# A change to a kernel

A Trainium2 kernel in Tile for eight cores. Each change is traced through the code before it is run; then its result is given, and at the end why.

## The inputs

From the reference program:

~~~python
D_MODEL = 1024
BATCH = 1
SEQ = 1024
DEPTH = 1
HEAD_DIM = 64
ATT_HEADS = 8
ATT_WIDTH = ATT_HEADS * HEAD_DIM
RWKV_HEADS = 8
RWKV_WIDTH = RWKV_HEADS * HEAD_DIM
MIX_WIDTH = ATT_WIDTH + RWKV_WIDTH
D_FF = 2816
N_DIRS = 2
DECAY_LORA = 64
ICLR_LORA = 64
GATE_LORA = 128
DILATED_PATTERNS = ((128, 1), (512, 4), (2048, 16))
ROPE_THETA = 10000.0
NORM_EPS = 1e-6
GN_EPS = 64e-5
ATT_IN = 3 * ATT_WIDTH
RWKV_IN = 3 * RWKV_WIDTH + N_DIRS * DECAY_LORA + N_DIRS * ICLR_LORA + GATE_LORA
IN_WIDTH = ATT_IN + RWKV_IN
kernel_name = "hymba_rwkv7_dilated_macaron_block"
_drawn_inputs = setup_float32
def setup_float32(seed: int = 0) -> dict:
    key = jax.random.key(0)
    keys = iter(jax.random.split(key, 40))
    def rnd(shape, scale):
        return scale * jax.random.normal(next(keys), (DEPTH,) + shape, jnp.float32)
    def gain(shape):
        return 1.0 + rnd(shape, 0.05)
    def unif(shape, lo, hi):
        return jax.random.uniform(next(keys), (DEPTH,) + shape, jnp.float32, lo, hi)
    x = jax.random.normal(next(keys), (BATCH, SEQ, D_MODEL), jnp.float32)
    return {
        "x": x,
        "ffn1_pre_g": gain((D_MODEL,)),
        "ffn1_w_gate": rnd((D_MODEL, D_FF), D_MODEL ** -0.5),
        "ffn1_w_up": rnd((D_MODEL, D_FF), D_MODEL ** -0.5),
        "ffn1_w_down": rnd((D_FF, D_MODEL), D_FF ** -0.5),
        "ffn1_post_g": gain((D_MODEL,)),
        "mix_pre_g": gain((D_MODEL,)),
        "w_in": rnd((D_MODEL, IN_WIDTH), D_MODEL ** -0.5),
        "rwkv_mu_prev": unif((RWKV_IN,), 0.0, 0.5),
        "rwkv_mu_next": unif((RWKV_IN,), 0.0, 0.5),
        "rwkv_w0": unif((N_DIRS, RWKV_WIDTH), -4.0, 1.0),
        "rwkv_w2": rnd((N_DIRS, DECAY_LORA, RWKV_WIDTH), 0.5 * DECAY_LORA ** -0.5),
        "rwkv_a0": rnd((N_DIRS, RWKV_WIDTH), 0.3),
        "rwkv_a2": rnd((N_DIRS, ICLR_LORA, RWKV_WIDTH), 0.5 * ICLR_LORA ** -0.5),
        "rwkv_g2": rnd((GATE_LORA, RWKV_WIDTH), GATE_LORA ** -0.5),
        "rwkv_k_k": 0.85 + rnd((RWKV_WIDTH,), 0.05),
        "rwkv_k_a": gain((RWKV_WIDTH,)),
        "rwkv_r_k": rnd((RWKV_HEADS, HEAD_DIM), 0.1),
        "rwkv_lnx_w": gain((RWKV_WIDTH,)),
        "rwkv_lnx_b": rnd((RWKV_WIDTH,), 0.02),
        "attn_out_g": gain((ATT_WIDTH,)),
        "w_out": rnd((MIX_WIDTH, D_MODEL), MIX_WIDTH ** -0.5),
        "mix_post_g": gain((D_MODEL,)),
        "ffn2_pre_g": gain((D_MODEL,)),
        "ffn2_w_gate": rnd((D_MODEL, D_FF), D_MODEL ** -0.5),
        "ffn2_w_up": rnd((D_MODEL, D_FF), D_MODEL ** -0.5),
        "ffn2_w_down": rnd((D_FF, D_MODEL), D_FF ** -0.5),
        "ffn2_post_g": gain((D_MODEL,)),
    }
def setup_float32(seed=0):
    import zlib
    import numpy as np
    out = dict(_drawn_inputs(seed))
    spreads = {}
    factors = {'rwkv_w2': 4.219,
     'rwkv_k_k': 123.809,
     'rwkv_k_a': 2.857,
     'rwkv_lnx_w': 3.8,
     'rwkv_lnx_b': 23.374,
     'ffn2_post_g': 3.939,
     'attn_out_g': 3.042,
     'rwkv_r_k': 4.221}
    for name, (base, spread) in spreads.items():
        noise = np.random.default_rng([zlib.crc32(name.encode()), seed]).standard_normal(out[name].shape)
        drawn = base * np.exp(spread * noise) if base else spread * noise
        out[name] = __import__('jax').numpy.asarray(drawn.astype(out[name].dtype))
    for name, factor in factors.items():
        out[name] = (out[name] * factor).astype(out[name].dtype)
    return out
def setup_inputs():
    return {k: jnp.asarray(v).astype(jnp.bfloat16) for k, v in setup_float32(0).items()}
~~~

## The kernel

This version passes the check below. Parts that the changes do not touch are left out, as marked.

~~~python
import math
import ml_dtypes
import numpy as np
import concourse.bass as bass
from concourse import mybir
A = mybir.AluOpType
F = mybir.ActivationFunctionType
X = mybir.AxisListType.X
BF = mybir.dt.bfloat16
F32 = mybir.dt.float32
GRP = [list(range(8))]
D, FF, H, HD, S = 1024, 2816, 8, 64, 1024
ALL = ("core_a", "core_b", "hbm")
CW = math.exp(-0.5)
KAPPA = 1.194731830736173
def input_shard_spec():
    return {
        "x": (None, ("core_a", "core_b"), None),
        "ffn1_w_gate": (None, None, "hbm"),
        "ffn1_w_up": (None, None, "hbm"),
        "ffn1_w_down": (None, "hbm", None),
        "rwkv_w0": (None, None, ALL),
# ... lines 23 to 35 left out
    ident = np.eye(128)
# ... lines 37 to 48 left out
    tok = np.arange(8)[None, :] * 128 + p[:, None]
    ang = tok[:, :, None] * inv
    cos = np.concatenate([np.cos(ang)] * 2, 2)
    sin = np.concatenate([-np.sin(ang), np.sin(ang)], 2)
# ... lines 53 to 69 left out
def kernel(tc, ins, outs):
    nc = tc.nc
    PE, V, ACT, G, SP = nc.tensor, nc.vector, nc.scalar, nc.gpsimd, nc.sync
# ... lines 73 to 77 left out
    EARLY = off['cos'][0]
    from contextlib import ExitStack
    with ExitStack() as top:
        cp = top.enter_context(tc.sbuf_pool(name="cp", bufs=1))
        sp = top.enter_context(tc.sbuf_pool(name="sp", bufs=1))
# ... lines 83 to 86 left out
        xs2 = wp1.tile([128, 2, D], BF, name="xs2")
# ... lines 88 to 92 left out
        xs = xs2[:, 0, :]
        con = cp.tile([128, EARLY], BF, name="con")
        ACT.dma_start(out=con[:, 0:128], in_=cdram[:, 0:128])
        def C(k):
            a, b = off[k]
            return con[:, a:b] if b <= EARLY else con2[:, a - EARLY:b - EARLY]
        mhalf = cp.tile([128, 8], F32, name="mhalf")
        G.memset(mhalf[:], -0.5)
        def gcol(name, eng=SP):
            b = cp.tile([128, 8], BF, name=name + "_gb")
            eng.dma_start(out=b[:], in_=ins[name][0].rearrange("(k p) -> p k", p=128))
            return b
        def grow(name, n=D, pool=cp):
            t = pool.tile([128, n], BF, name=name + "_gr")
            SP.dma_start(out=t[:], in_=ins[name][0:1, :].broadcast_to([128, n]))
            return t
        gp1 = gcol("ffn1_pre_g", ACT)
        yall = cp.tile([128, 8, 128], BF, name="yall")
        SYNC = mybir.DependencyInfo(mybir.DependencyClass.Sync, mybir.DependencyReason.DATA)
        NOSYNC = mybir.DependencyInfo(mybir.DependencyClass.NoSync, mybir.DependencyReason.DATA)
        def after(d_, trig):
            tc.add_manual_dep(d_.ins, trig.ins.name, SYNC, reason="collective first")
        def gate(trig):
            g = sp.tile([1, 1], F32, name="gate_t", bufs=4)
            m = G.memset(g[:], 0.0)
            tc.add_manual_dep(m.ins, trig.ins.name, NOSYNC, reason="behind the send")
            return m
        def rstd_of(ss):
            v = sp.tile([128, 1], F32, name="rs_v", bufs=2)
            V.scalar_tensor_tensor(v[:], ss[:, 0:1], 1e-6, ss[:, 1:2], A.add, A.add)
            r = sp.tile([128, 1], F32, name="rs_r", bufs=2)
            G.tensor_tensor(r[:], v[:], mhalf[:, 0:1], A.pow)
            return r
        HH = [slice(0, 512), slice(512, 1024)]
        def sumsq(srcs):
            ss = sp.tile([128, 2], F32, name="ss", bufs=2)
            for i in range(2):
                junk = sp.tile([128, 512], BF, name="junk", bufs=2)
                ACT.activation(junk[:], srcs[i], F.Square, scale=1.0 / 32, accum_out=ss[:, i:i + 1])
            return ss
        def transpose_in(xn, gb, psum, tag):
            hT = []
            for i in range(2):
                pt = psum.tile([128, 4, 128], BF, name="ptr", tag=tag)
                for k in range(4):
                    PE.transpose(pt[:, k, :], xn[i][:, k * 128:(k + 1) * 128], C("ident"))
                t = sp.tile([128, 4, 128], BF, name=f"hT{i}")
                V.tensor_tensor(t[:], pt[:], gb[:, 4 * i:4 * i + 4].unsqueeze(2).broadcast_to([128, 4, 128]), A.mult)
                hT.append(t)
            return lambda k: hT[k // 4][:, k % 4, :]
        def postnorm(pf, gq, src, scale, dst):
            r = rstd_of(sumsq([p[:] for p in pf]))
            for i in range(2):
                t = sp.tile([128, 512], F32, name="pn_t", bufs=2)
                V.scalar_tensor_tensor(t[:], pf[i][:], r[:], gq[:, HH[i]], A.mult, A.mult)
                V.scalar_tensor_tensor(dst(i), t[:], scale, src[:, HH[i]], A.mult, A.add)
        wi = wip.tile([128, 8, 3456], BF, name="wi")
        F1 = [(0, 2), (2, 3), (5, 3), (8, 3)]
        src_g = ins["ffn1_w_gate"][0].rearrange("(k p) n -> p k n", p=128)
        src_u = ins["ffn1_w_up"][0].rearrange("(k p) n -> p k n", p=128)
        src_d = ins["ffn1_w_down"][0].rearrange("(c p) n -> p c n", p=128)
        wgu = []
        for i, (f0, nf) in enumerate(F1):
            t = wp1.tile([128, 2, 8, nf * 128], BF, name=f"wgu{i}")
            wgu.append(t)
        wd1 = wp1.tile([128, 11, D], BF, name="wd1")
        win = ins["w_in"][0].rearrange("(k p) n -> p k n", p=128)
        prow = cp.tile([16, 128], BF, name="prow")
        G.memset(prow[:], 0.0)
        wbd = cp.tile([128, 2, 128], BF, name="wbd")
        G.memset(wbd[:], 0.0)
        w0r = cp.tile([1, 128], BF, name="w0r")
        g2s = cp.tile([128, 64], BF, name="g2s")
        lnw, lnb, ago = (cp.tile([128, 64], BF, name=n_) for n_ in ("lnw", "lnb", "ago"))
        gpm, gp2 = cp.tile([128, 8], BF, name="gpm"), cp.tile([128, 8], BF, name="gp2")
        gq1 = wp1.tile([128, D], BF, name="gq1")
        on128, on64 = cp.tile([128, 128], BF, name="on128"), cp.tile([64, 1], BF, name="on64")
        on1 = cp.tile([1, 128], BF, name="on1")
        for t in (on128, on64, on1):
# ... lines 172 to 194 left out
        def load(o_, i_, n=2):
            d_ = SP.dma_start(out=o_, in_=i_)
            for _ in range(min(n, len(small))):
                a_, b_ = small.pop(0)
                SP.dma_start(out=a_, in_=b_)
            return d_
        def load_wi(a_, b_, g=None):
            d_ = load(wi[:, :, a_:b_], win[:, :, a_:b_], 3)
            if g is not None:
                after(d_, g)
        for i, (f0, nf) in enumerate(F1):
# ... lines 206 to 215 left out
        fall = [wp1.tile([128, 8, 512], BF, name=f"fall{i}") for i in range(2)]
        fmine = [wp1.tile([128, 512], BF, name=f"fmine{i}") for i in range(2)]
        h1 = sp.tile([128, D], F32, name="h1")
        with tc.psum_pool(name="f1a", bufs=1) as pfp, tc.psum_pool(name="f1b", bufs=4) as ps:
            hT2 = wp1.tile([128, 8, 2, 128], BF, name="hT2")
            for j in range(2):
                ss = sp.tile([128, 1], F32, name="ss1", bufs=2)
                junk = wp1.tile([128, D], BF, name="junk1", bufs=2)
# ... lines 224 to 228 left out
                r = sp.tile([128, 1], F32, name="rs_r", bufs=2)
                G.tensor_tensor(r[:], ss[:], mhalf[:, 0:1], A.pow)
                xn = wp1.tile([128, D], BF, name="xn1", bufs=2)
                V.tensor_scalar(xn[:], xs2[:, j, :], r[:], None, A.mult)
                pt = ps.tile([128, 8, 128], BF, name="ptr", tag="gu")
# ... lines 234 to 236 left out
            aT = wp1.tile([128, 11, 256], BF, name="aT1")
            for i, (f0, nf) in enumerate(F1):
                for j in range(nf):
                    gu = ps.tile([128, 2, 256], F32, name="gu")
# ... lines 241 to 244 left out
                    sl = wp1.tile([128, 256], BF, name="sl", bufs=2)
                    ACT.activation(sl[:], gu[:, 0], F.Silu)
                    V.tensor_tensor(aT[:, f0 + j, :], sl[:], gu[:, 1], A.mult)
            pf2 = [[pfp.tile([128, 512], F32, name=f"pf{j}{i}") for i in range(2)] for j in range(2)]
            def down(j, hh, last=True):
                for c in range(11):
                    PE.matmul(pf2[j][hh][:], aT[:, c, 128 * j:128 * j + 128],
                              wd1[:, c, hh * 512:(hh + 1) * 512], start=(c == 0), stop=(c == 10 and last))
# ... lines 253 to 271 left out
            pcp = ps.tile([128, 16], BF, name="pcp", tag="gu")
            PE.transpose(pcp[:], prow[:], con[0:16, 0:16])
            pcol, pcb, cen = cp.tile([128, 16], F32, name="pcol"), cp.tile([128, 16], BF, name="pcb"), cp.tile([128, 5], F32, name="cen")
# ... lines 275 to 280 left out
            omka = cp.tile([128, 1], F32, name="omka")
            G.tensor_scalar(omka[:], kac, -1.0, 1.0, A.mult, A.add)
            dum = sp.tile([1, 1], F32, name="dum")
            postnorm(pf2[0], gq1, xs, 0.5, lambda i: h1[:, HH[i]])
            ACT.activation(dum[:], h1[0:1, 0:1], F.Sigmoid)
        wps.close()
        exs = ExitStack()
        ex = exs.enter_context(tc.sbuf_pool(name="ex", bufs=1, reuse_waits="tile"))
        con2 = ex.tile([128, ncon - EARLY], BF, name="con2")
        mdt = ex.tile([8, 1024], BF, name="mdt")
        everyR = ex.tile([128, 8, 192], BF, name="everyR")
        everyA = ex.tile([128, 8, 196], BF, name="everyA")
        lall = ex.tile([128, 8, 3, 130], BF, name="lall")
        mineR = wip.tile([128, 8, 192], BF, name="mineR")
        mineA = wip.tile([128, 8, 196], BF, name="mineA")
        lm = wip.tile([128, 3, 130], BF, name="lm")
        lt_ = wip.tile([128, 384], BF, name="lt_")
        G.memset(lm[:], 0.0)
        qT, kT = ex.tile([128, 1024], BF, name="qT"), ex.tile([128, 1024], BF, name="kT")
# ... lines 300 to 303 left out
        HF = [slice(0, 64), slice(64, 128)]
        v3 = lambda ap: ap.rearrange("p (a b) -> p a b", b=128)
        c16 = lambda ap: ap.rearrange("p (c t) -> p c t", t=64)
        cs = lambda c: slice(64 * c, 64 * c + 64)
        hs = lambda h: slice(512 * h, 512 * h + 512)
        bc = lambda k, n: C(k).unsqueeze(1).broadcast_to([128, n, off[k][1] - off[k][0]])
        def E(name, shape=(128, 1024), dt=BF):
            return ex.tile(list(shape), dt, name=name, tag=dict(tmp="th", kka="kx", prod="sqk").get(name, name))
        with tc.psum_pool(name="zps", bufs=6) as zp, tc.psum_pool(name="zpt", bufs=1) as zpt:
            rz = rstd_of(sumsq([h1[:, HH[i]] for i in range(2)]))
            hb = [sp.tile([128, 512], BF, name=f"hb{i}") for i in range(2)]
            for i in range(2):
                ACT.activation(hb[i][:], h1[:, HH[i]], F.Copy)
            hT = transpose_in(hb, gpm, zp, "zt")
            def zcols(o, n):
                zt = zp.tile([128, 512], F32, name="zt")
                for k in range(8):
                    PE.matmul(zt[:, 0:n], hT(k), wi[:, k, o:o + n], start=(k == 0), stop=(k == 7))
                return zt
            zt = zcols(3072, 384)
            ACT.activation(lt_[:], zt[:, 0:384], F.Copy, scale=rz[:])
            zl = zpt.tile([128, 3, 128], BF, name="zl")
# ... lines 326 to 329 left out
            for l in range(3):
                V.scalar_tensor_tensor(lm[:, l, 2:130], zl[:, l, :], pcol[:, l:l + 1], lm[:, l, 2:130], A.mult, A.add)
                V.scalar_tensor_tensor(lm[:, l, 0:128], zl[:, l, :], pcol[:, 3 + l:4 + l], lm[:, l, 0:128], A.mult, A.add)
            def zout(o, dst, on_act):
                zt = zcols(o, 512)
                z3 = zt[:].rearrange("p (c d) -> p c d", d=64)
                if on_act:
                    ACT.activation(dst, z3, F.Copy, scale=rz[:])
                else:
                    V.tensor_scalar(dst, z3, rz[:], None, A.mult)
            with tc.collective(replica_groups=GRP, shared_outs=[everyR[:], lall[:], everyA[:]], sems=3) as cc:
# ... lines 341 to 357 left out
                ZU = lambda shape=(128, 512), dt=F32: zp.tile(list(shape), dt, name="zt")
# ... lines 359 to 371 left out
                for hh in range(2):
                    pl = ZU()
                    PE.matmul(pl[:], wbd[:, 1, :], lall[:, 4 * hh:4 * hh + 4, 1, 1:129], start=True, stop=True)
                    ACT.activation(aa[:, hs(hh)], pl[:], F.Sigmoid, bias=a0c)
                ACT.activation(v3(sgd[:]), lall[:, :, 2, 1:129], F.Sigmoid)
                zrk, zv = E("zrk", (128, 1026)), E("zv", (64, 1026))
                for t in (zrk, zv):
# ... lines 379 to 388 left out
                TAPS = ((0, 0), (2, 1), (1, 2))
# ... lines 390 to 404 left out
                for i in range(8):
                    PE.matmul(pss[:, i:i + 1], sqk[0:64, 128 * i:128 * i + 128], on64[:], start=True, stop=True)
                ssm = E("ssm", (128, 8), F32)
                V.tensor_scalar(ssm[:], pss[:], 1e-24, None, A.max)
                rdg = E("rdg", (128, 8, 128))
                rinv = []
                for hh in range(2):
                    q4 = slice(4 * hh, 4 * hh + 4)
                    G.tensor_tensor(ssm[:, q4], ssm[:, q4], mhalf[:, q4], A.pow)
                    V.tensor_tensor(rdg[:, q4], bc("ident", 4), ssm[:, q4].unsqueeze(2).broadcast_to([128, 4, 128]), A.mult)
                    pl = ZU()
                    PE.matmul(pl[:], on128[:], rdg[:, q4, :], start=True, stop=True)
                    rinv.append(pl)
                EI, Ei, EX = E("EI"), E("Ei"), E("EX")
                for q in range(4):
                    pl = ZU((128, 2, 2, 128))
                    for i in range(2):
                        for dd in range(2):
                            PE.matmul(pl[HF[dd], i].rearrange("p a b -> p (a b)"), sgw[:, 2 * q + i, HF[dd]], C("u%d" % dd), start=True, stop=True)
                    ACT.activation(v3(EX[:])[:, 2 * q:2 * q + 2], pl[:, :, 1], F.Exp, scale=-CW)
                    ACT.activation(v3(EI[:])[:, 2 * q:2 * q + 2], pl[:, :, 0], F.Exp, scale=-CW)
                    ACT.activation(v3(Ei[:])[:, 2 * q:2 * q + 2], pl[:, :, 0], F.Exp, scale=CW)
                DC = E("DC", (128, 16), F32)
                V.tensor_copy(DC[0:64], c16(EI[0:64])[:, :, 63])
                V.tensor_copy(DC[64:128], c16(EI[64:128])[:, :, 0])
                zout(512, mineA[:, :, 64:128], True)
                kk, kka, kd, tmp = E("kk"), E("kka"), E("kd"), E("tmp")
                AR = E("AR", (128, 16, 2, 64))
                be, ka = E("be"), E("ka")
                G.tensor_scalar(tmp[:], aa[:], kac, omka[:], A.mult, A.add)
                for hh in range(2):
# ... lines 436 to 446 left out
                trig = gate(cc.last_trigger)
                cc.wait_inc(r3, 16, acquire=[everyA[:]])
        wins.close()
        pre = top.enter_context(tc.sbuf_pool(name="pre", bufs=1, side="right", reuse_waits="tile"))
        G2 = [(0, 4), (4, 4), (8, 4), (12, 4), (16, 6)]
        s2g = ins["ffn2_w_gate"][0].rearrange("(k p) n -> p k n", p=128)
        s2u = ins["ffn2_w_up"][0].rearrange("(k p) n -> p k n", p=128)
        s2d = ins["ffn2_w_down"][0].rearrange("(c p) n -> p c n", p=128)
        gqm, gq2 = grow("mix_post_g", pool=pre), grow("ffn2_post_g", pool=pre)
        wo = pre.tile([128, 8, D], BF, name="wo_t")
        for s_ in range(2):
# ... lines 458 to 461 left out
        def load_gu(i, pool, trig):
            f0, nf = G2[i]
            t = pool.tile([128, 2, 8, nf * 128], BF, name=f"w2gu{i}")
            for u, sr in enumerate((s2g, s2u)):
                after(SP.dma_start(out=t[:, u], in_=sr[:, :, f0 * 128:(f0 + nf) * 128]), trig)
            w2.append(t)
        NPRE = 1
        for i in range(NPRE):
            load_gu(i, pre, trig)
        with ExitStack() as mx:
            bp = mx.enter_context(tc.sbuf_pool(name="bp", bufs=1, reuse_waits="tile"))
            pu = mx.enter_context(tc.psum_pool(name="pu", bufs=4))
            pa = mx.enter_context(tc.psum_pool(name="pa", bufs=2))
            py = mx.enter_context(tc.psum_pool(name="py", bufs=1))
            TAG = dict(
# ... lines 477 to 479 left out
            def B(name, shape=(128, 1024), dt=BF):
                t = TAG.get(name, name)
                return bp.tile(list(shape), dt, name=name, tag=t, bufs=2 if t in "XYR" else 1)
            def U(shape=(128, 512), dt=F32):
                return pu.tile(list(shape), dt, name="u", tag="u")
            def PA(shape=(128, 512), dt=F32):
                return pa.tile(list(shape), dt, name="pa", tag="pa")
            qk4 = everyA[:, :, 0:128].rearrange("p r (u f) -> p r u f", f=32)
            t1, t2 = B("t1"), B("t2")
            t1i = V.tensor_tensor(v3(t1[:]), everyA[:, :, 0:128], v3(C("cos")), A.mult)
            t24 = t2[:].rearrange("p (r u f) -> p r u f", u=4, f=32)
            sn4 = C("sin").rearrange("p (r u f) -> p r u f", u=4, f=32)
            for e in range(2):
                G.tensor_tensor(t24[:, :, e::2, :], qk4[:, :, 1 - e::2, :], sn4[:, :, e::2, :], A.mult)
            V.tensor_tensor(t1[:], t1[:], t2[:], A.add)
            for u, dst in enumerate((qT, kT)):
                pt = PA((64, 1024), BF)
                for i in range(8):
                    PE.transpose(pt[:, 128 * i:128 * i + 128], t1[:, 128 * i + 64 * u:128 * i + 64 * u + 64], C("ident"))
                if u:
                    ACT.activation(dst[0:64], pt[:], F.Copy)
                else:
                    V.tensor_copy(dst[0:64], pt[:])
            def mm(o, l, r, start=True, stop=True):
                PE.matmul(o, l, r, start=start, stop=stop)
            def each(fn, per, evac):
                nb = 512 // per
                for b in range(16 // nb):
                    pw = U((128, nb, per))
                    for c in range(nb):
                        for dd in range(2):
                            fn(pw[HF[dd], c, :], HF[dd], b * nb + c)
                    evac(pw, slice(b * nb, (b + 1) * nb))
# ... lines 513 to 515 left out
            P = B("P", (128, 8, 1024))
            max_todo = [(a_, b_) for a_ in range(8) for b_ in range(2)]
            exp_todo = list(max_todo)
            def att_max(n):
                for _ in range(n):
                    qt, hh = max_todo.pop(0)
                    s_ps = PA()
                    PE.matmul(s_ps[:], qT[:, 128 * qt:128 * qt + 128], kT[:, hs(hh)], start=True, stop=True)
                    y0 = o_b + 896 - 128 * qt + 512 * hh
                    V.tensor_tensor_reduce(junk2[:], s_ps[:], con2[:, y0:y0 + 512], 1.0, -1e30, A.add, A.max,
                                           nm2[:, hh, qt:qt + 1])
                if not max_todo:
                    V.tensor_tensor(nm[:], nm2[:, 0], nm2[:, 1], A.max)
                    nmb = B("nmb", (128, 8))
                    V.tensor_copy(nmb[:], nm[:])
                    pm = PA((8, 128), BF)
                    PE.transpose(pm[:], nmb[:], C("ident"))
                    V.tensor_tensor(v3(qT[64:72]), pm[:].unsqueeze(1).broadcast_to([8, 8, 128]), v3(mdt[:]), A.mult)
            def att_exp(n):
                for _ in range(min(n, len(exp_todo))):
                    kt, hh = exp_todo.pop(0)
                    sT = PA()
                    y0 = o_b + 896 - 128 * kt + 512 * hh
                    PE.matmul(sT[:], C("ident"), con2[:, y0:y0 + 512], start=True, stop=False)
                    PE.matmul(sT[:], kT[:, 128 * kt:128 * kt + 128], qT[:, hs(hh)], start=False, stop=True)
                    ACT.activation(P[:, kt, hs(hh)], sT[:], F.Exp, scale=0.125 / KAPPA)
            fl = lambda ap: ap.rearrange("p u t -> p (u t)")
            MT, NT, Nr = B("MT", (128, 16, 128)), B("NT", (128, 16, 128)), B("Nr", (128, 16, 128))
            each(lambda o, p, c: mm(o, be[p, cs(c)], fl(AR[p, c])), 128,
                 lambda pw, s_: V.tensor_tensor(MT[:, s_, :], pw[:], bc("mm", 4), A.mult))
            att_max(2)
            Xn = B("X0", (128, 16, 64))
            each(lambda o, p, c: mm(o, AR[p, c, 0, :], be[p, cs(c)]), 64,
                 lambda pw, s_: V.tensor_tensor(Xn[:, s_, :], pw[:], bc("mx", 8), A.mult))
            def evn(pw, s_):
                ACT.activation(Nr[:, s_, :], pw[:], F.Copy)
                G.tensor_tensor(NT[:, s_, :], Nr[:, s_, :], bc("mn", 4), A.mult)
            each(lambda o, p, c: mm(o, ka[p, cs(c)], fl(AR[p, c])), 128, evn)
            att_max(4)
            Vt, vtk = B("Vt", (128, 16, 64)), B("vtk", (128, 8, 64))
            for b in range(2):
                pw = U((128, 8, 64))
                for c in range(8):
                    for dd in range(2):
                        for j in range(3):
                            o = 64 * (8 * b + c) + (0, 2, 1)[j]
                            mm(pw[HF[dd], c, :], zv[:, o:o + 64], dv[:, j], j == 0, j == 2)
                ACT.activation(Vt[:, 8 * b:8 * b + 8], pw[:], F.Copy)
            pw = U((128, 8, 64))
            for i in range(8):
                for j in range(3):
                    o = 128 * i + (0, 2, 1)[j]
                    mm(pw[:, i, :], zv[:, o:o + 128], dv[:, j], j == 0, j == 2)
            ACT.activation(vtk[:], pw[:], F.Copy)
            def tok(src, dst):
                pw = U((128, 16, 64), BF)
                for c in range(16):
                    for dd in range(2):
                        PE.transpose(pw[HF[dd], c, :], src(HF[dd], c), C("i64")[HF[dd]])
                ACT.activation(dst, pw[:], F.Copy)
            AZ, Bt, Kt = B("AZ", (128, 16, 2, 64)), B("Bt", (128, 16, 64)), B("Kt", (128, 16, 64))
            tok(lambda p, c: AR[p, c, 0, :], AZ[:, :, 0, :])
            tok(lambda p, c: be[p, cs(c)], Bt[:])
            tok(lambda p, c: ka[p, cs(c)], Kt[:])
            b8 = lambda ap: ap.unsqueeze(2).broadcast_to([128, 8, 64])
            f8 = lambda ap: ap.unsqueeze(1).broadcast_to([128, 8, 64])
            pg_ = PA((128, 8, 64))
            for i in range(8):
# ... lines 584 to 598 left out
            def group_norm(g):
                yp = Yp[g]
                q4 = slice(4 * g, 4 * g + 4)
                s0, s1, s2 = (st[:, i, q4] for i in range(3))
                ys, yq = Ys[:, q4], ysq[:, q4]
                b4 = lambda ap: ap.unsqueeze(2).broadcast_to([128, 4, 64])
                if g == 0:
                    pick, ys_, b4_ = (lambda t: t[:, 2:6]), ys, b4(s2)
                else:
                    x2 = lambda ap: ap.rearrange("p (x a) d -> p x a d", a=2)
                    pick, ys_, b4_ = (lambda t: x2(t)[:, 0::3]), x2(ys), x2(b4(s2))
                V.tensor_reduce(s0, yp[:], X, A.add)
                V.tensor_scalar(s0, s0, 1.0 / 64, None, A.mult)
                V.tensor_tensor(ys, yp[:], b4(s0), A.subtract)
                ACT.activation(yq, ys, F.Square)
                V.tensor_reduce(s1, yq, X, A.add)
                V.tensor_scalar(s1, s1, 1.0 / 64, 64e-5, A.mult, A.add)
                G.tensor_tensor(s2, s1, mhalf[:, q4], A.pow)
                V.tensor_tensor(ys_, ys_, pick(lg[:]), A.mult)
                V.tensor_tensor(ys_, ys_, b4_, A.mult)
                V.tensor_tensor(pick(ymine[:, :, 64:128]), ys_, pick(base[:]), A.add)
# ... lines 620 to 640 left out
            WU = B("WU", (128, 16, 2, 64))
# ... lines 642 to 644 left out
            PT, Q = B("PT", (128, 16, 64)), B("Q", (128, 16, 64), F32)
            each(lambda o, p, c: mm(o, WU[p, c, 0, :], Bt[p, c, :]), 64,
                 lambda pw, s_: V.tensor_tensor(PT[:, s_, :], bc("i64", 8), pw[:], A.subtract))
            def qf(o, p, c):
                mm(o, Kt[p, c, :], Vt[p, c, :], True, False)
                mm(o, Bt[p, c, :], WU[p, c, 1, :], False, True)
            each(qf, 64, lambda pw, s_: V.tensor_tensor(Q[:, s_, :], pw[:], DC[:, s_].unsqueeze(2).broadcast_to([128, 8, 64]), A.mult))
            att_exp(2)
            GT = B("GT", (128, 16, 64))
# ... lines 654 to 658 left out
            Yp = [py.tile([128, 4, 64], F32, name=f"Yp{i}") for i in range(2)]
            def yout(c):
                j = c // 2
                pos = (0, j - 2) if 2 <= j < 6 else (1, j if j < 2 else j - 4)
                o = Yp[pos[0]][64 * (c % 2):64 * (c % 2) + 64, pos[1], :]
                mm(o, NT[:, c, 64:128], Vt[:, c, :], True, False)
                mm(o, MT[:, c, 64:128], WU[:, c, 1, :], False, False)
                mm(o, GT[:, c, :], Sa[:, c, :], False, True)
            for i in range(15):
                for dd in range(2):
                    p, c, n = (HF[0], i, i + 1) if dd == 0 else (HF[1], 15 - i, 14 - i)
                    pc = U((128, 64))
                    mm(pc[p, :], PT[p, c, :], Sa[p, c, :])
                    V.scalar_tensor_tensor(Sa[p, n, :], pc[p, :], DC[p, c:c + 1], Q[p, c, :], A.mult, A.add)
                if i >= 7:
                    yout(i + 1 if i < 14 else 15)
                    yout(14 - i)
                if i == 11:
                    group_norm(0)
                if i % 2 == 0:
                    att_exp(1)
            group_norm(1)
            att_exp(16)
            oa, osq = B("oa", (128, 8, 64), F32), B("osq", (128, 8, 64), F32)
            rd, st2 = B("rd", (128, 8), F32), B("st2", (128, 2, 8), F32)
            for b in range(2):
                po = PA((128, 4, 65))
                for j in range(4):
                    qt = 4 * b + j
# ... lines 688 to 697 left out
                G.tensor_tensor(s1, s0, mhalf[:, q4], A.pow)
                V.tensor_tensor(oa[:, q4], oa[:, q4], ago[:].unsqueeze(1).broadcast_to([128, 4, 64]), A.mult)
                V.tensor_tensor(ymine[:, q4, 0:64], oa[:, q4], s1.unsqueeze(2).broadcast_to([128, 4, 64]), A.mult)
            with tc.collective(replica_groups=GRP, shared_outs=[yall[:]], sems=1) as cc:
                (r1,) = cc.sems
# ... lines 703 to 706 left out
        with tc.sbuf_pool(name="wp2", bufs=1, reuse_waits="tile") as wp2:
            for i in range(NPRE, len(G2)):
                load_gu(i, wp2, trig)
            wd2 = wp2.tile([128, 22, D], BF, name="wd2")
# ... lines 711 to 713 left out
            h2 = sp.tile([128, D], F32, name="h2")
            with tc.psum_pool(name="ops", bufs=1) as op:
                yT = []
                for i in range(2):
                    pt = op.tile([128, 4, 128], BF, name=f"pty{i}")
                    for c in range(4):
                        PE.transpose(pt[:, c, :], yall[:, 4 * i + c, :], C("ident"))
                    t = sp.tile([128, 4, 128], BF, name=f"hT{i}")
# ... lines 722 to 726 left out
                po = [op.tile([128, 512], F32, name=f"po{i}") for i in range(2)]
                for hh in range(2):
                    for c in range(8):
                        PE.matmul(po[hh][:], yT[c // 4][:, c % 4, :], wo[:, c, hs(hh)], start=(c == 0), stop=(c == 7))
                postnorm(po, gqm, h1, 1.0, lambda i: h2[:, HH[i]])
            with tc.psum_pool(name="f2a", bufs=1) as pfp, tc.psum_pool(name="f2b", bufs=4) as ps:
                r = rstd_of(sumsq([h2[:, HH[i]] for i in range(2)]))
                xn = [sp.tile([128, 512], BF, name=f"hb{i}") for i in range(2)]
                for i in range(2):
                    V.tensor_scalar(xn[i][:], h2[:, HH[i]], r[:], None, A.mult)
                hT = transpose_in(xn, gp2, ps, "gu")
                aT = wp2.tile([128, 22, 128], BF, name="aT2")
                for i, (f0, nf) in enumerate(G2):
                    for j in range(0, nf, 2):
                        gu = ps.tile([128, 2, 2, 128], F32, name="gu")
                        for u in range(2):
                            for jj in range(2):
                                for k in range(8):
                                    PE.matmul(gu[:, u, jj, :], w2[i][:, u, k, (j + jj) * 128:(j + jj + 1) * 128], hT(k),
                                              start=(k == 0), stop=(k == 7))
                        sl = wp2.tile([128, 2, 128], BF, name="sl2", bufs=2)
                        ACT.activation(sl[:], gu[:, 0], F.Silu)
                        V.tensor_tensor(aT[:, f0 + j:f0 + j + 2, :], sl[:], gu[:, 1], A.mult)
                pf = [pfp.tile([128, 512], F32, name=f"pf{i}") for i in range(2)]
                for hh in range(2):
                    for c in range(22):
                        PE.matmul(pf[hh][:], aT[:, c, :], wd2[:, c, hs(hh)], start=(c == 0), stop=(c == 21))
                ob = [sp.tile([128, 512], BF, name=f"hb{i}") for i in range(2)]
                postnorm(pf, gq2, h2, 0.5, lambda i: ob[i][:])
        with tc.sbuf_pool(name="fin", bufs=1) as fp:
            oall = [fp.tile([128, 8, 512], BF, name=f"oall{i}") for i in range(2)]
# ... lines 758 to 765 left out
~~~

## The check

Each version is built for the chip and then run in the instruction-level simulator with its race detector on. The run must end, and the outputs must be finite and agree with the reference within bounds. A version can fail by a data race, a semaphore race, a deadlock, NaN or inf, wrong values, a read of memory that it has not written, or a refusal by the build. The simulator fills memory that was never written with NaN and refuses most reads of bytes that still belong to an earlier tile. Tile gives a tile its slot at its first write; tiles of one tag take their slots in the order in which the code first writes them, while other ready work may be reordered; a deadlock over slots is found when the kernel is built. The race detector takes semaphore waits and drains, with what follows from them, as order. Queue order serves between TensorE's matmuls and transposes, except in the row-tile case below; on another engine it does not order a compute instruction's write after an earlier compute instruction's read, whatever the distance. It also counts as data races, when nothing orders them, two engines on one PSUM bank and 32-partition quadrant, reads included; two matmuls from different row tiles of one tiling mode into one bank and quadrant; and two Pool instructions in which different Q7 cores both read or both write the same 16 partitions, the cores being counted from each operand's start partition. A wait on an engine's compute instruction covers its earlier compute instructions. Most reads of SBUF or PSUM bytes last written under another tensor's name are refused, padding included.

## Change 1, to the kernel above

~~~diff
--- before.py
+++ after.py
@@ -141,11 +141,18 @@
                 hT.append(t)
             return lambda k: hT[k // 4][:, k % 4, :]
         def postnorm(pf, gq, src, scale, dst):
+            pg = []
+            for i in range(2):
+                t = sp.tile([128, 512], F32, name="pn_t", bufs=2)
+                V.scalar_tensor_tensor(t[:], pf[i][:], scale, gq[:, HH[i]], A.mult, A.mult)
+                pg.append(t)
             r = rstd_of(sumsq([p[:] for p in pf]))
             for i in range(2):
-                t = sp.tile([128, 512], F32, name="pn_t", bufs=2)
-                V.scalar_tensor_tensor(t[:], pf[i][:], r[:], gq[:, HH[i]], A.mult, A.mult)
-                V.scalar_tensor_tensor(dst(i), t[:], scale, src[:, HH[i]], A.mult, A.add)
+                V.scalar_tensor_tensor(dst[i][:], pg[i][:], r[:], src[:, HH[i]], A.mult, A.add)
+            def fin(keep):
+                for i in range(2):
+                    V.scalar_tensor_tensor(keep[:, HH[i]], pg[i][:], r[:], src[:, HH[i]], A.mult, A.add)
+            return fin
         wi = wip.tile([128, 8, 3456], BF, name="wi")
         F1 = [(0, 2), (2, 3), (5, 3), (8, 3)]
         src_g = ins["ffn1_w_gate"][0].rearrange("(k p) n -> p k n", p=128)
@@ -167,8 +174,8 @@
         gpm, gp2 = cp.tile([128, 8], BF, name="gpm"), cp.tile([128, 8], BF, name="gp2")
         gq1 = wp1.tile([128, D], BF, name="gq1")
         on128, on64 = cp.tile([128, 128], BF, name="on128"), cp.tile([64, 1], BF, name="on64")
-        on1 = cp.tile([1, 128], BF, name="on1")
-        for t in (on128, on64, on1):
+        on1, onf = cp.tile([1, 128], BF, name="on1"), cp.tile([128, 128], F32, name="onf")
+        for t in (on128, on64, on1, onf):
             G.memset(t[:], 1.0)
         row = lambda i, n=1: prow[i:i + n, :]
         row2 = lambda i: prow[i:i + 1, :].rearrange("o (a b) -> o a b", b=64)
@@ -281,8 +288,8 @@
             omka = cp.tile([128, 1], F32, name="omka")
             G.tensor_scalar(omka[:], kac, -1.0, 1.0, A.mult, A.add)
             dum = sp.tile([1, 1], F32, name="dum")
-            postnorm(pf2[0], gq1, xs, 0.5, lambda i: h1[:, HH[i]])
-            ACT.activation(dum[:], h1[0:1, 0:1], F.Sigmoid)
+            hb = [sp.tile([128, 512], BF, name=f"hb{i}") for i in range(2)]
+            keep = postnorm(pf2[0], gq1, xs, 0.5, hb)
         wps.close()
         exs = ExitStack()
         ex = exs.enter_context(tc.sbuf_pool(name="ex", bufs=1, reuse_waits="tile"))
@@ -309,12 +316,11 @@
         bc = lambda k, n: C(k).unsqueeze(1).broadcast_to([128, n, off[k][1] - off[k][0]])
         def E(name, shape=(128, 1024), dt=BF):
             return ex.tile(list(shape), dt, name=name, tag=dict(tmp="th", kka="kx", prod="sqk").get(name, name))
-        with tc.psum_pool(name="zps", bufs=6) as zp, tc.psum_pool(name="zpt", bufs=1) as zpt:
-            rz = rstd_of(sumsq([h1[:, HH[i]] for i in range(2)]))
-            hb = [sp.tile([128, 512], BF, name=f"hb{i}") for i in range(2)]
-            for i in range(2):
-                ACT.activation(hb[i][:], h1[:, HH[i]], F.Copy)
+        with tc.psum_pool(name="zps", bufs=7) as zp, tc.psum_pool(name="zpt", bufs=1) as zpt:
             hT = transpose_in(hb, gpm, zp, "zt")
+            rz = rstd_of(sumsq([t[:] for t in hb]))
+            ACT.activation(dum[:], rz[0:1, :], F.Sigmoid)
+            keep(h1)
             def zcols(o, n):
                 zt = zp.tile([128, 512], F32, name="zt")
                 for k in range(8):
@@ -374,6 +380,15 @@
                     PE.matmul(pl[:], wbd[:, 1, :], lall[:, 4 * hh:4 * hh + 4, 1, 1:129], start=True, stop=True)
                     ACT.activation(aa[:, hs(hh)], pl[:], F.Sigmoid, bias=a0c)
                 ACT.activation(v3(sgd[:]), lall[:, :, 2, 1:129], F.Sigmoid)
+                EI, Ei, EX = E("EI"), E("Ei"), E("EX")
+                pd = []
+                for q in range(4):
+                    pl = ZU((128, 2, 2, 128))
+                    for i in range(2):
+                        for dd in range(2):
+                            PE.matmul(pl[HF[dd], i].rearrange("p a b -> p (a b)"), sgw[:, 2 * q + i, HF[dd]], C("u%d" % dd), start=True, stop=True)
+                    ACT.activation(v3(EX[:])[:, 2 * q:2 * q + 2], pl[:, :, 1], F.Exp, scale=-CW)
+                    pd.append(pl)
                 zrk, zv = E("zrk", (128, 1026)), E("zv", (64, 1026))
                 for t in (zrk, zv):
                     G.memset(t[:, 0:1], 0.0)
@@ -406,6 +421,13 @@
                     PE.matmul(pss[:, i:i + 1], sqk[0:64, 128 * i:128 * i + 128], on64[:], start=True, stop=True)
                 ssm = E("ssm", (128, 8), F32)
                 V.tensor_scalar(ssm[:], pss[:], 1e-24, None, A.max)
+                for q, pl in enumerate(pd):
+                    ACT.activation(v3(EI[:])[:, 2 * q:2 * q + 2], pl[:, :, 0], F.Exp, scale=-CW)
+                    ACT.activation(v3(Ei[:])[:, 2 * q:2 * q + 2], pl[:, :, 0], F.Exp, scale=CW)
+                DC = E("DC", (128, 16), F32)
+                V.tensor_copy(DC[0:64], c16(EI[0:64])[:, :, 63])
+                V.tensor_copy(DC[64:128], c16(EI[64:128])[:, :, 0])
+                zout(512, mineA[:, :, 64:128], True)
                 rdg = E("rdg", (128, 8, 128))
                 rinv = []
                 for hh in range(2):
@@ -415,19 +437,6 @@
                     pl = ZU()
                     PE.matmul(pl[:], on128[:], rdg[:, q4, :], start=True, stop=True)
                     rinv.append(pl)
-                EI, Ei, EX = E("EI"), E("Ei"), E("EX")
-                for q in range(4):
-                    pl = ZU((128, 2, 2, 128))
-                    for i in range(2):
-                        for dd in range(2):
-                            PE.matmul(pl[HF[dd], i].rearrange("p a b -> p (a b)"), sgw[:, 2 * q + i, HF[dd]], C("u%d" % dd), start=True, stop=True)
-                    ACT.activation(v3(EX[:])[:, 2 * q:2 * q + 2], pl[:, :, 1], F.Exp, scale=-CW)
-                    ACT.activation(v3(EI[:])[:, 2 * q:2 * q + 2], pl[:, :, 0], F.Exp, scale=-CW)
-                    ACT.activation(v3(Ei[:])[:, 2 * q:2 * q + 2], pl[:, :, 0], F.Exp, scale=CW)
-                DC = E("DC", (128, 16), F32)
-                V.tensor_copy(DC[0:64], c16(EI[0:64])[:, :, 63])
-                V.tensor_copy(DC[64:128], c16(EI[64:128])[:, :, 0])
-                zout(512, mineA[:, :, 64:128], True)
                 kk, kka, kd, tmp = E("kk"), E("kka"), E("kd"), E("tmp")
                 AR = E("AR", (128, 16, 2, 64))
                 be, ka = E("be"), E("ka")
@@ -484,22 +493,6 @@
                 return pu.tile(list(shape), dt, name="u", tag="u")
             def PA(shape=(128, 512), dt=F32):
                 return pa.tile(list(shape), dt, name="pa", tag="pa")
-            qk4 = everyA[:, :, 0:128].rearrange("p r (u f) -> p r u f", f=32)
-            t1, t2 = B("t1"), B("t2")
-            t1i = V.tensor_tensor(v3(t1[:]), everyA[:, :, 0:128], v3(C("cos")), A.mult)
-            t24 = t2[:].rearrange("p (r u f) -> p r u f", u=4, f=32)
-            sn4 = C("sin").rearrange("p (r u f) -> p r u f", u=4, f=32)
-            for e in range(2):
-                G.tensor_tensor(t24[:, :, e::2, :], qk4[:, :, 1 - e::2, :], sn4[:, :, e::2, :], A.mult)
-            V.tensor_tensor(t1[:], t1[:], t2[:], A.add)
-            for u, dst in enumerate((qT, kT)):
-                pt = PA((64, 1024), BF)
-                for i in range(8):
-                    PE.transpose(pt[:, 128 * i:128 * i + 128], t1[:, 128 * i + 64 * u:128 * i + 64 * u + 64], C("ident"))
-                if u:
-                    ACT.activation(dst[0:64], pt[:], F.Copy)
-                else:
-                    V.tensor_copy(dst[0:64], pt[:])
             def mm(o, l, r, start=True, stop=True):
                 PE.matmul(o, l, r, start=start, stop=stop)
             def each(fn, per, evac):
@@ -515,7 +508,7 @@
             nm, nm2 = B("nm", (128, 8), F32), B("nm2", (128, 2, 8), F32)
             P = B("P", (128, 8, 1024))
             max_todo = [(a_, b_) for a_ in range(8) for b_ in range(2)]
-            exp_todo = list(max_todo)
+            exp_todo = [(a_, b_) for b_ in range(2) for a_ in range(8)]
             def att_max(n):
                 for _ in range(n):
                     qt, hh = max_todo.pop(0)
@@ -543,15 +536,31 @@
             MT, NT, Nr = B("MT", (128, 16, 128)), B("NT", (128, 16, 128)), B("Nr", (128, 16, 128))
             each(lambda o, p, c: mm(o, be[p, cs(c)], fl(AR[p, c])), 128,
                  lambda pw, s_: V.tensor_tensor(MT[:, s_, :], pw[:], bc("mm", 4), A.mult))
-            att_max(2)
+            xi = []
             Xn = B("X0", (128, 16, 64))
             each(lambda o, p, c: mm(o, AR[p, c, 0, :], be[p, cs(c)]), 64,
-                 lambda pw, s_: V.tensor_tensor(Xn[:, s_, :], pw[:], bc("mx", 8), A.mult))
+                 lambda pw, s_: xi.append(V.tensor_tensor(Xn[:, s_, :], pw[:], bc("mx", 8), A.mult)))
             def evn(pw, s_):
                 ACT.activation(Nr[:, s_, :], pw[:], F.Copy)
                 G.tensor_tensor(NT[:, s_, :], Nr[:, s_, :], bc("mn", 4), A.mult)
             each(lambda o, p, c: mm(o, ka[p, cs(c)], fl(AR[p, c])), 128, evn)
-            att_max(4)
+            qk4 = everyA[:, :, 0:128].rearrange("p r (u f) -> p r u f", f=32)
+            t1, t2 = B("t1"), B("t2")
+            t1i = V.tensor_tensor(v3(t1[:]), everyA[:, :, 0:128], v3(C("cos")), A.mult)
+            tc.add_manual_dep(t1i.ins, xi[-1].ins.name, NOSYNC, reason="rwkv first")
+            t24 = t2[:].rearrange("p (r u f) -> p r u f", u=4, f=32)
+            sn4 = C("sin").rearrange("p (r u f) -> p r u f", u=4, f=32)
+            for e in range(2):
+                G.tensor_tensor(t24[:, :, e::2, :], qk4[:, :, 1 - e::2, :], sn4[:, :, e::2, :], A.mult)
+            V.tensor_tensor(t1[:], t1[:], t2[:], A.add)
+            for u, dst in enumerate((qT, kT)):
+                pt = PA((64, 1024), BF)
+                for i in range(8):
+                    PE.transpose(pt[:, 128 * i:128 * i + 128], t1[:, 128 * i + 64 * u:128 * i + 64 * u + 64], C("ident"))
+                if u:
+                    ACT.activation(dst[0:64], pt[:], F.Copy)
+                else:
+                    V.tensor_copy(dst[0:64], pt[:])
             Vt, vtk = B("Vt", (128, 16, 64)), B("vtk", (128, 8, 64))
             for b in range(2):
                 pw = U((128, 8, 64))
@@ -561,22 +570,28 @@
                             o = 64 * (8 * b + c) + (0, 2, 1)[j]
                             mm(pw[HF[dd], c, :], zv[:, o:o + 64], dv[:, j], j == 0, j == 2)
                 ACT.activation(Vt[:, 8 * b:8 * b + 8], pw[:], F.Copy)
+                att_max(1)
             pw = U((128, 8, 64))
             for i in range(8):
                 for j in range(3):
                     o = 128 * i + (0, 2, 1)[j]
                     mm(pw[:, i, :], zv[:, o:o + 128], dv[:, j], j == 0, j == 2)
             ACT.activation(vtk[:], pw[:], F.Copy)
-            def tok(src, dst):
+            def tok(src, dst, dve):
                 pw = U((128, 16, 64), BF)
                 for c in range(16):
                     for dd in range(2):
                         PE.transpose(pw[HF[dd], c, :], src(HF[dd], c), C("i64")[HF[dd]])
-                ACT.activation(dst, pw[:], F.Copy)
+                if dve:
+                    V.tensor_copy(dst, pw[:])
+                else:
+                    ACT.activation(dst, pw[:], F.Copy)
             AZ, Bt, Kt = B("AZ", (128, 16, 2, 64)), B("Bt", (128, 16, 64)), B("Kt", (128, 16, 64))
-            tok(lambda p, c: AR[p, c, 0, :], AZ[:, :, 0, :])
-            tok(lambda p, c: be[p, cs(c)], Bt[:])
-            tok(lambda p, c: ka[p, cs(c)], Kt[:])
+            tok(lambda p, c: AR[p, c, 0, :], AZ[:, :, 0, :], True)
+            att_max(2)
+            tok(lambda p, c: be[p, cs(c)], Bt[:], False)
+            att_max(2)
+            tok(lambda p, c: ka[p, cs(c)], Kt[:], True)
             b8 = lambda ap: ap.unsqueeze(2).broadcast_to([128, 8, 64])
             f8 = lambda ap: ap.unsqueeze(1).broadcast_to([128, 8, 64])
             pg_ = PA((128, 8, 64))
@@ -599,7 +614,7 @@
             def group_norm(g):
                 yp = Yp[g]
                 q4 = slice(4 * g, 4 * g + 4)
-                s0, s1, s2 = (st[:, i, q4] for i in range(3))
+                s0, s1, s2, s3 = (st[:, i, q4] for i in range(4))
                 ys, yq = Ys[:, q4], ysq[:, q4]
                 b4 = lambda ap: ap.unsqueeze(2).broadcast_to([128, 4, 64])
                 if g == 0:
@@ -607,13 +622,15 @@
                 else:
                     x2 = lambda ap: ap.rearrange("p (x a) d -> p x a d", a=2)
                     pick, ys_, b4_ = (lambda t: x2(t)[:, 0::3]), x2(ys), x2(b4(s2))
+                ACT.activation(yq, yp[:], F.Square, scale=0.125)
                 V.tensor_reduce(s0, yp[:], X, A.add)
                 V.tensor_scalar(s0, s0, 1.0 / 64, None, A.mult)
+                V.tensor_reduce(s1, yq, X, A.add)
+                V.tensor_tensor(s3, s0, s0, A.mult)
+                V.tensor_tensor(s1, s1, s3, A.subtract)
+                V.tensor_scalar(s1, s1, 0.0, 64e-5, A.max, A.add)
+                G.tensor_tensor(s2, s1, mhalf[:, q4], A.pow)
                 V.tensor_tensor(ys, yp[:], b4(s0), A.subtract)
-                ACT.activation(yq, ys, F.Square)
-                V.tensor_reduce(s1, yq, X, A.add)
-                V.tensor_scalar(s1, s1, 1.0 / 64, 64e-5, A.mult, A.add)
-                G.tensor_tensor(s2, s1, mhalf[:, q4], A.pow)
                 V.tensor_tensor(ys_, ys_, pick(lg[:]), A.mult)
                 V.tensor_tensor(ys_, ys_, b4_, A.mult)
                 V.tensor_tensor(pick(ymine[:, :, 64:128]), ys_, pick(base[:]), A.add)
@@ -664,24 +681,9 @@
                 mm(o, NT[:, c, 64:128], Vt[:, c, :], True, False)
                 mm(o, MT[:, c, 64:128], WU[:, c, 1, :], False, False)
                 mm(o, GT[:, c, :], Sa[:, c, :], False, True)
-            for i in range(15):
-                for dd in range(2):
-                    p, c, n = (HF[0], i, i + 1) if dd == 0 else (HF[1], 15 - i, 14 - i)
-                    pc = U((128, 64))
-                    mm(pc[p, :], PT[p, c, :], Sa[p, c, :])
-                    V.scalar_tensor_tensor(Sa[p, n, :], pc[p, :], DC[p, c:c + 1], Q[p, c, :], A.mult, A.add)
-                if i >= 7:
-                    yout(i + 1 if i < 14 else 15)
-                    yout(14 - i)
-                if i == 11:
-                    group_norm(0)
-                if i % 2 == 0:
-                    att_exp(1)
-            group_norm(1)
-            att_exp(16)
             oa, osq = B("oa", (128, 8, 64), F32), B("osq", (128, 8, 64), F32)
             rd, st2 = B("rd", (128, 8), F32), B("st2", (128, 2, 8), F32)
-            for b in range(2):
+            def att_out(b):
                 po = PA((128, 4, 65))
                 for j in range(4):
                     qt = 4 * b + j
@@ -698,6 +700,21 @@
                 G.tensor_tensor(s1, s0, mhalf[:, q4], A.pow)
                 V.tensor_tensor(oa[:, q4], oa[:, q4], ago[:].unsqueeze(1).broadcast_to([128, 4, 64]), A.mult)
                 V.tensor_tensor(ymine[:, q4, 0:64], oa[:, q4], s1.unsqueeze(2).broadcast_to([128, 4, 64]), A.mult)
+            for i in range(15):
+                for dd in range(2):
+                    p, c, n = (HF[0], i, i + 1) if dd == 0 else (HF[1], 15 - i, 14 - i)
+                    pc = U((128, 64))
+                    mm(pc[p, :], PT[p, c, :], Sa[p, c, :])
+                    V.scalar_tensor_tensor(Sa[p, n, :], pc[p, :], DC[p, c:c + 1], Q[p, c, :], A.mult, A.add)
+                if i >= 7:
+                    yout(i + 1 if i < 14 else 15)
+                    yout(14 - i)
+                if i == 11:
+                    group_norm(0)
+                att_exp(1)
+                if i in (5, 13):
+                    att_out(i // 8)
+            group_norm(1)
             with tc.collective(replica_groups=GRP, shared_outs=[yall[:]], sems=1) as cc:
                 (r1,) = cc.sems
                 cc.remote_dma_broadcast_einops(yall[:], ymine[:], remote_sem=r1, rearrange="R p S f -> S p R f")
@@ -728,13 +745,16 @@
                 for hh in range(2):
                     for c in range(8):
                         PE.matmul(po[hh][:], yT[c // 4][:, c % 4, :], wo[:, c, hs(hh)], start=(c == 0), stop=(c == 7))
-                postnorm(po, gqm, h1, 1.0, lambda i: h2[:, HH[i]])
+                hb = [sp.tile([128, 512], BF, name=f"hb{i}") for i in range(2)]
+                keep = postnorm(po, gqm, h1, 1.0, hb)
             with tc.psum_pool(name="f2a", bufs=1) as pfp, tc.psum_pool(name="f2b", bufs=4) as ps:
-                r = rstd_of(sumsq([h2[:, HH[i]] for i in range(2)]))
-                xn = [sp.tile([128, 512], BF, name=f"hb{i}") for i in range(2)]
-                for i in range(2):
-                    V.tensor_scalar(xn[i][:], h2[:, HH[i]], r[:], None, A.mult)
-                hT = transpose_in(xn, gp2, ps, "gu")
+                hT = transpose_in(hb, gp2, ps, "gu")
+                r = rstd_of(sumsq([t[:] for t in hb]))
+                ACT.activation(dum[:], r[0:1, :], F.Silu)
+                keep(h2)
+                rdf = wp2.tile([128, 128], F32, name="rdf")
+                V.tensor_scalar(rdf[:], C("ident"), r[:], None, A.mult)
+                rbc = wp2.tile([128, 128], F32, name="rbc")
                 aT = wp2.tile([128, 22, 128], BF, name="aT2")
                 for i, (f0, nf) in enumerate(G2):
                     for j in range(0, nf, 2):
@@ -744,15 +764,21 @@
                                 for k in range(8):
                                     PE.matmul(gu[:, u, jj, :], w2[i][:, u, k, (j + jj) * 128:(j + jj + 1) * 128], hT(k),
                                               start=(k == 0), stop=(k == 7))
+                        if i + j == 0:
+                            pr = ps.tile([128, 128], F32, name="pr", tag="gu")
+                            PE.matmul(pr[:], onf[:], rdf[:], start=True, stop=True)
+                            V.tensor_copy(rbc[:], pr[:])
+                        gn = wp2.tile([128, 2, 2, 128], F32, name="gn", bufs=2)
+                        V.tensor_tensor(gn[:], gu[:], rbc[:].unsqueeze(1).unsqueeze(1).broadcast_to([128, 2, 2, 128]), A.mult)
                         sl = wp2.tile([128, 2, 128], BF, name="sl2", bufs=2)
-                        ACT.activation(sl[:], gu[:, 0], F.Silu)
-                        V.tensor_tensor(aT[:, f0 + j:f0 + j + 2, :], sl[:], gu[:, 1], A.mult)
+                        ACT.activation(sl[:], gn[:, 0], F.Silu)
+                        G.tensor_tensor(aT[:, f0 + j:f0 + j + 2, :], sl[:], gn[:, 1], A.mult)
                 pf = [pfp.tile([128, 512], F32, name=f"pf{i}") for i in range(2)]
                 for hh in range(2):
                     for c in range(22):
                         PE.matmul(pf[hh][:], aT[:, c, :], wd2[:, c, hs(hh)], start=(c == 0), stop=(c == 21))
                 ob = [sp.tile([128, 512], BF, name=f"hb{i}") for i in range(2)]
-                postnorm(pf, gq2, h2, 0.5, lambda i: ob[i][:])
+                postnorm(pf, gq2, h2, 0.5, ob)
         with tc.sbuf_pool(name="fin", bufs=1) as fp:
             oall = [fp.tile([128, 8, 512], BF, name=f"oall{i}") for i in range(2)]
             with tc.collective(replica_groups=GRP, shared_outs=[o[:] for o in oall], sems=2) as cc:
~~~

### Trace

1. The hunks, in order.
- `postnorm`: `pg` tiles (tag `pn_t`, 2 slots) are made first. `dst` becomes a list of tiles. A closure `fin(keep)` is returned.
- `onf`: [128,128] F32 in `cp`, memset to 1.
- First postnorm: writes `hb` (pool `sp`) and keeps the closure. The `h1` write leaves this block.
- zps: 6 to 7 slots. `transpose_in(hb)`, `rz`, the `dum` activation, then `keep(h1)`.
- EI/Ei/EX: matmuls earlier, four `pl` tiles held in `pd`. The EI/Ei exps, DC and `zout(512)` also move up.
- Rope block (`t1`, `t2`, `qT`, `kT`): moved after the `evn` each, with a NOSYNC dependency on the last `xi`.
- `exp_todo` order, `att_max` placement, `tok` on DVE or ACT.
- `group_norm`: one-pass variance, with a row `st[:, 3]`.
- `att_out(b)`: called inside the scan at i = 5 and 13. `att_exp` runs every trip.
- Mixer postnorm and FFN2: `hb`, `keep(h2)`, `rdf`, `rbc`, `pr`, `gn`. The multiply moves to Pool.

2. postnorm arithmetic. `t = pf*scale*gq`, then `t*r + src`, equals the old `(pf*r*gq)*scale + src`. Each instruction has one PSUM tensor at most. `r` is a [128,1] F32 scalar. The values are equal apart from rounding.

3. Slots of `pn_t`, `rs_r` and `hb`. `pn_t` has 2 slots and both are held until `keep`. The next postnorm is written after `keep(h1)`, so the order works. For `rs_r`, the stage-one loop takes two, postnorm's `r` is the third and `rz` the fourth. `r` is released by `keep(h1)` and `rz` by the last zout. The mixer `r` and the FFN2 `r` follow as fifth and sixth, and `keep(h2)` frees the fifth before the final one. `hb` has one slot per name, and its last readers precede its next writer. No cycle appears here.

4. What does `keep(h1)` read, and is it alive? The closure evaluates `V.scalar_tensor_tensor(keep[:, HH[i]], pg[i][:], r[:], src[:, HH[i]], A.mult, A.add)`.
- `pg` and `r` live in `sp`, which `top` keeps open.
- `h1` lives in `sp` and is first written here.
- `src` is the argument `xs`, from `xs = xs2[:, 0, :]`, and `xs2 = wp1.tile([128, 2, D], BF, name="xs2")`. That is a tile of `wp1`, 4096 bytes per partition.

In the passing code every read of `xs` stood inside the f1a/f1b block, before `wps.close()`.

5. Which pool does `wps.close()` end? The opening lines 83 to 86 are left out. The printed uses narrow it down: `wip` is still used afterwards (`mineR = wip.tile(...)`) until `wins.close()`, while no `wp1.tile` appears after `wps.close()`. All stage-one weights (`wgu`, `wd1`) and `fall` are in `wp1`, and `ex` is opened right after the close. So `wps` holds `wp1`.

6. Does something else take those bytes before the read? In program order: `wps.close()`, then `ex` with `reuse_waits="tile"`, then `con2`, `mdt`, `everyR`, `everyA`, `lall`, `qT`, `kT`, and only then `transpose_in`, `rz` and `keep(h1)`.
- `wp1` holds at least `wgu` (2·8·1408·2 = 45056 bytes) and `wd1` (22528), with `fall` at 16384 more. `ex` exists to reuse that space.
- `xs2` is the first printed tile of `wp1` and `con2` the first of `ex`, so an overlap near the base is likely. The exact addresses are not printed.
- `reuse_waits="tile"` lets an `ex` writer start once the old tile's accesses are over. For `xs2`, the accesses before the close end with the two `dst[i]` instructions. The fin reads are traced after the close.
- `con2`'s DMA takes no data from this stage. `keep(h1)` is traced after the two `hT` evacuations and after `rz` (ACT squares, a Pool pow).

The read of `xs` therefore reaches bytes whose tile has been released and whose space belongs to an `ex` tile. If that tile has been written, the bytes are under another name and the read is refused. Had it gone through, `h1` would hold wrong residuals. Could the release wait for the later read? Releases depend on a tile's accessors, but these accessors come after the pool is closed, and no printed line extends the life of `xs2`.

7. Is the same true of `keep(h2)`? Its `src` is `h1` in `sp`, and `gq` is not read by fin. This one is sound.

8. `pd` slots. Four of seven `zt` slots stay held until the EI/Ei exps, leaving three for `pss` and the unseen tap matmuls (lines 390 to 404 left out). With zpt at 1, the banks total 8. The printed lines show no shortage.

9. Attention counts. `att_max`: before 2+4, after 1+1+2+2 = 6, so the unseen remainder of 10 still fits. `att_exp`: 6 before the scan, then one per trip. At i=5 that is 6+6 = 12, with all eight kt of hh=0, which qt 0..3 read. By i=13 all 16 are done, so hh=1 is complete. Correct.

10. `group_norm`. `Square` with scale 0.125 gives y²/64, whose sum is the mean square; subtracting s0² gives the variance. `st[:, 3, q4]` needs a fourth row, and the allocation of `st` is left out. Group 0 covers c 4..11, all written by i=10, before the call at i=11. Whether other tiles share the tags of `t1` and `t2` is in the unseen TAG lines.

11. FFN2. `pr = onf.T @ rdf` gives r[token] in every row, both operands F32. `gn = gu*rbc` scales both halves before Silu. The Pool multiply reads only SBUF (`sl`, `gn`). `pr` shares tag `gu` with 4 slots, and only the first `gu` is held while it is made. Growth in `wp2` is 512+512+4096 bytes. It closes.

12. Weighing. The fault met first is `keep(h1)` reading `xs2` after `wps.close()`, with `ex` tiles allotted over that space. It lies early in the run and, in the code, stands before the slot questions of step 8 and the unseen `st` of step 10. The forecast is a refused read of bytes that belong to another tile. The remaining doubt is whether the builder stretches the lifetime of `xs2` past the close.

Verdict before the run: it reads memory that it has not written, or goes out of bounds (chance of passing: 12 in 100).

### Result

The version passed the check.

## Why change 1 passed

A near version was refused by the build:

~~~text
ValueError: I-546: Engine Pool is invalid for TensorScalarPtr instruction. Must be DVE. A scalar_tensor_tensor runs only on the Vector engine (DVE), and the compiler refuses the program. Use nc.vector.scalar_tensor_tensor
~~~

From that version to this one:

~~~diff
--- before.py
+++ after.py
@@ -141,5 +141,5 @@
                 hT.append(t)
             return lambda k: hT[k // 4][:, k % 4, :]
-        def postnorm(pf, gq, src, scale, dst, keep=None):
+        def postnorm(pf, gq, src, scale, dst):
             pg = []
             for i in range(2):
@@ -150,7 +150,8 @@
             for i in range(2):
                 V.scalar_tensor_tensor(dst[i][:], pg[i][:], r[:], src[:, HH[i]], A.mult, A.add)
-            if keep is not None:
+            def fin(keep):
                 for i in range(2):
-                    G.scalar_tensor_tensor(keep[:, HH[i]], pg[i][:], r[:], src[:, HH[i]], A.mult, A.add)
+                    V.scalar_tensor_tensor(keep[:, HH[i]], pg[i][:], r[:], src[:, HH[i]], A.mult, A.add)
+            return fin
         wi = wip.tile([128, 8, 3456], BF, name="wi")
         F1 = [(0, 2), (2, 3), (5, 3), (8, 3)]
@@ -289,5 +290,5 @@
             dum = sp.tile([1, 1], F32, name="dum")
             hb = [sp.tile([128, 512], BF, name=f"hb{i}") for i in range(2)]
-            postnorm(pf2[0], gq1, xs, 0.5, hb, h1)
+            keep = postnorm(pf2[0], gq1, xs, 0.5, hb)
         wps.close()
         exs = ExitStack()
@@ -320,4 +321,5 @@
             rz = rstd_of(sumsq([t[:] for t in hb]))
             ACT.activation(dum[:], rz[0:1, :], F.Sigmoid)
+            keep(h1)
             def zcols(o, n):
                 zt = zp.tile([128, 512], F32, name="zt")
@@ -745,9 +747,10 @@
                         PE.matmul(po[hh][:], yT[c // 4][:, c % 4, :], wo[:, c, hs(hh)], start=(c == 0), stop=(c == 7))
                 hb = [sp.tile([128, 512], BF, name=f"hb{i}") for i in range(2)]
-                postnorm(po, gqm, h1, 1.0, hb, h2)
+                keep = postnorm(po, gqm, h1, 1.0, hb)
             with tc.psum_pool(name="f2a", bufs=1) as pfp, tc.psum_pool(name="f2b", bufs=4) as ps:
                 hT = transpose_in(hb, gp2, ps, "gu")
                 r = rstd_of(sumsq([t[:] for t in hb]))
                 ACT.activation(dum[:], r[0:1, :], F.Silu)
+                keep(h2)
                 rdf = wp2.tile([128, 128], F32, name="rdf")
                 V.tensor_scalar(rdf[:], C("ident"), r[:], None, A.mult)
~~~

The place most easily broken is `keep(h1)`. It stands after `wps.close()`, yet reads `src`, which is `xs2[:, 0, :]` from `wp1`. That `wps` owns `wp1` is likely; the line is left out. Tile makes a tile's release depend on all of its accessors and schedules only when the context exits. The two late reads therefore count among the accessors of `xs2`, and a writer that reuses its bytes must wait for them. No cycle arises: the reads need only `pg`, `r` and `xs2`, and the `transpose_in` and `rz` work before them needs `hb`, `gpm`, `mhalf` and `con`, none of which is in `ex`. The run passed, which agrees with this but does not print the mechanism.

The near version failed on something else, the engine. It issued `G.scalar_tensor_tensor(keep[:, HH[i]], ...)`, and the build answered "Engine Pool is invalid for TensorScalarPtr instruction. Must be DVE". The rule comes from the message. Here the line is `V.scalar_tensor_tensor(keep[:, HH[i]], pg[i][:], r[:], src[:, HH[i]], A.mult, A.add)`. It is wrapped in `fin`, so the first one is traced after `transpose_in`, whose `hT` tiles the next matmuls read. The Pool work added in FFN2 is a plain `G.tensor_tensor` on SBUF tiles, which this build accepted.

On a chip. No chip run of this version is shown, and a pass in the simulator leaves that open.

The trace in hindsight. Step 6 went wrong, and step 12 rested on it. It held that "these accessors come after the pool is closed, and no printed line extends the life of `xs2`". That assumed, unchecked, that closing the pool during tracing ends the tile. A release depends on every accessor, and slots are given when the whole program is scheduled. The reads inside `keep(h1)` extend the life themselves. The question to ask was whether they wait for anything in `ex`; the printed operands show that they do not.

Step 6 also treated a likely overlap of addresses as a fault without showing a missing wait. Step 2 checked the PSUM count and scalar shape of the new instructions but never said that `scalar_tensor_tensor` is legal only on `V`, the point on which the near version failed. The counts recomputed in steps 6, 9, 10 and 11 (45056, 22528 and 16384 bytes; 6 `att_max`; 12 and 16 `att_exp`; c 4 to 11 by i = 10; 4096 bytes for `gn`) are right.

To carry over. When a deferred closure reads a tile after its Tile pool is closed, check whether that read waits on anything in a pool that reuses the tile's bytes, rather than treating the close as the end of the tile. When work moves between engines, check each instruction's engine first: `scalar_tensor_tensor` runs only on the Vector engine.
